# A change to a kernel

A Trainium2 kernel in raw Bass for eight cores. Each change is traced through the code before it is run; then its result is given, and at the end why.

## The inputs

From the reference program:

~~~python
D_MODEL = 1024
BATCH = 8
SEQ = 4096
DEPTH = 1
DA_HEADS = 4
DA_V_DIM = D_MODEL // (2 * DA_HEADS)
DA_HEAD_DIM = DA_V_DIM // 2
A_QK = DA_HEADS * 2 * DA_HEAD_DIM
A_V = DA_HEADS * DA_V_DIM
Q_BLOCK = 128
GLA_HEADS = 4
GLA_DV = D_MODEL // (2 * GLA_HEADS)
GLA_DK = GLA_DV // 2
B_QK = GLA_HEADS * GLA_DK
B_V = GLA_HEADS * GLA_DV
GLA_GATE_RANK = 16
GLA_TAU = 16.0
GLA_CHUNK = 64
RMS_EPS = 1e-6
SPLITS = (A_QK, A_QK, A_V, A_V,
          B_QK, B_QK, B_V, B_V, GLA_GATE_RANK,
          D_MODEL, D_MODEL)
D_IN = sum(SPLITS)
kernel_name = 'hybrid_diffattn_gla_gated_merge'
def setup_inputs(seed: int = 0) -> dict:
    key = jax.random.key(seed)
    ks = jax.random.split(key, 16)
    L = DEPTH
    nrm = jax.random.normal
    f32 = jnp.float32
    return {
        'x': nrm(ks[0], (BATCH, SEQ, D_MODEL), f32),
        'g_pre': 1.0 + 0.05 * nrm(ks[1], (L, D_MODEL), f32),
        'w_in': nrm(ks[2], (L, D_MODEL, D_IN), f32) * D_MODEL ** -0.5,
        'lam_q1': 0.1 * nrm(ks[3], (L, DA_HEAD_DIM), f32),
        'lam_k1': 0.1 * nrm(ks[4], (L, DA_HEAD_DIM), f32),
        'lam_q2': 0.1 * nrm(ks[5], (L, DA_HEAD_DIM), f32),
        'lam_k2': 0.1 * nrm(ks[6], (L, DA_HEAD_DIM), f32),
        'g_sub_a': 1.0 + 0.05 * nrm(ks[7], (L, DA_V_DIM), f32),
        'w_alpha': nrm(ks[8], (L, GLA_GATE_RANK, B_QK), f32) * GLA_GATE_RANK ** -0.5,
        'b_alpha': 0.1 * nrm(ks[9], (L, B_QK), f32),
        'g_sub_b': 1.0 + 0.05 * nrm(ks[10], (L, GLA_DV), f32),
        'w_up_a': nrm(ks[11], (L, A_V, D_MODEL), f32) * A_V ** -0.5,
        'w_up_b': nrm(ks[12], (L, B_V, D_MODEL), f32) * B_V ** -0.5,
        'w_out': nrm(ks[13], (L, D_MODEL, D_MODEL), f32) * D_MODEL ** -0.5,
        'g_post': 1.0 + 0.05 * nrm(ks[14], (L, D_MODEL), f32),
    }
~~~

## The kernel

This version passes the check below. Parts that the changes do not touch are left out, as marked.

~~~python
import math
from contextlib import ExitStack
import numpy as np
import ml_dtypes
import concourse.bass as bass
import concourse.mybir as mybir
from concourse.bass_utils import run_bass_kernel_spmd
F32 = mybir.dt.float32
BF16 = mybir.dt.bfloat16
AF = mybir.ActivationFunctionType
ALU = mybir.AluOpType
AX = mybir.AxisListType
# ... lines 13 to 23 left out
NSLOT = 7
# ... lines 25 to 42 left out
QKV = ["QA0", "QA1", "KA0", "KA1", "VA0", "VA1"]
# ... lines 44 to 60 left out
def last_group(i):
    nm, t = LOADS[i]
    p = int(nm[-1])
    return {"QA": ("q", t, 2 * p + 1), "KA": ("k", t, 2 * p + 1), "VA": ("v", t, 3), "ZA": ("za", t, 3), "VB": ("vb", t, 3),
# ... lines 65 to 74 left out
NCONV = sum(8 if PIECES[nm][0] == "fm" else 4 for nm in PIECES)
def conv_by(n):
    return "act" if n % 2 == 1 else "dve"
# ... lines 78 to 84 left out
XROWS = x_rows()
MODEL_ENGINES = ("pe", "act", "dve", "pool", "sp")
LATENCY = {"pe": 0.144, "act": 0.025, "dve": 0.025, "pool": 0.07, "sp": 0.04}
# ... lines 88 to 97 left out
class ModelEngine:
    def __init__(self, model, name):
        self.model = model
        self.name = name
        self.now = 7.3
# ... lines 103 to 107 left out
    def wait_ge(self, *event):
        self.settle()
        self.need = max(self.need, self.model.time_of(event))
    def on(self, part, *event):
        part.need = max(part.need, self.model.time_of(event))
# ... lines 113 to 118 left out
    def settle(self):
        p = self.last
        if p is None:
            return
        self.last = None
        start = max(self.now, p.need + LATENCY[self.name])
        end = start + p.time
        self.now = end - 0.06
        if self.name == "pe":
            self.now, end = end, end + 0.166
        elif self.name == "sp":
            self.now = start + 0.43
            self.model.dma = max(self.model.dma, start + 1.0) + p.time
            end = self.model.dma + 0.9
        self.since = start
        for e in p.events:
            self.model.when[e] = end
# ... lines 136 to 142 left out
    def activation(self, out, in_, func, scale=1.0, bias=0.0, accum_out=None):
# ... lines 144 to 146 left out
        staged = 0.13 if func == AF.Copy and in_.dtype == F32 else 0.0
        return self.part(0.065 + 0.00104 * out.free_size() + load + staged + (0.09 if accum_out is not None else 0.0))
# ... lines 149 to 174 left out
class Model:
    def __init__(self):
        self.when = {}
# ... lines 178 to 180 left out
    def queue(self, engine):
        return engine
    def inc(self, part, sem, *events, by=1):
        part.events += events
    def time_of(self, event):
        return self.when.get(event, 0.0)
    def run(self, name, *args):
        for e in MODEL_ENGINES:
            if name in self.does[e]:
                self.does[e][name](*args)
                self.engines[e].settle()
    def now(self, e):
        return self.engines[e].now
    def late(self, events):
        events = [e for n in events for e in ([n] if isinstance(n, tuple) else n())]
        return max([self.when.get(e, self.now("pe") + 50.0) + LATENCY["pe"] - self.now("pe") for e in events] + [0.0])
# ... lines 197 to 203 stand in the diff
    chains = []
    def chain_off(key, *steps):
        chains.append([key, list(steps), None])
    def advance(c):
        _, _, fn = c[1].pop(0)
        c[2] = None
        if not c[1]:
            chains.remove(c)
        fn()
    def is_due(c):
        e, needs, _ = c[1][0]
        t = now("pe")
        if any(n not in model.when for n in needs):
            return False
        if e == "pe":
            return model.late(needs) <= 0.0 and bank_late(1) <= 0.0
        if max([model.when[n] for n in needs] + [0.0]) > max(t, now(e)):
            return False
        if c[2] is None:
            c[2] = t
        return now(e) <= t + SLACK or t > c[2] + PATIENCE
    def run_due():
        again = True
        while again:
            again = False
            for c in list(chains):
                if c in chains and is_due(c):
# ... lines 231 to 236 stand in the diff
                while len(c[1]) > left:
                    advance(c)
    idle = ["f0", "f1", "q0", "q1", "q2"]
    uses = {b: 0 for b in idle}
    def bank_time(b):
        return model.time_of(("free", b, uses[b] - 1))
    def bank_late(n):
        return max(sorted(bank_time(b) for b in idle)[n - 1] + LATENCY["pe"] - now("pe"), 0.0) if len(idle) >= n else 99.0
    def take():
        b = min(idle, key=bank_time)
        idle.remove(b)
        uses[b] += 1
        return b, uses[b] - 1
    def give(bn):
        idle.append(bn[0])
    def once():
        bn = take()
        give(bn)
        return bn
    xs = {"loaded": 0, "limit": 1, "extra": False}
# ... lines 257 to 259 left out
    def x_free(i):
        if i < 7:
            return i
        for k in (0, 1, 2) + ((7,) if xs["extra"] and i < len(XROWS) - 8 else ()):
            if k not in x_owner:
                return k
        return None
    def x_load(done=None):
        if done is not None:
            del x_owner[done]
        while xs["loaded"] < min(len(XROWS), xs["limit"]):
            i = xs["loaded"]
            k = x_free(i)
            if k is None:
                return
            x_owner[k] = i
            x_slot[i] = k
            put("x_load", i, k, x_before.get(k))
# ... lines 278 to 289 stand in the diff
            i = XROWS.index(g, i + 1)
        assert i < xs["loaded"]
        return i
    def x_limit(n):
        xs["limit"] = n
        x_load()
    ring = {"loaded": 0, "used": 0}
    pend = []
    owed = {}
    count = {"stage": 0, "conv": 0}
    def stage_piece(i):
        nm = LOADS[i][0]
        parts = []
        for part in range(4):
            n = count["stage"]
            count["stage"] += 1
            put("stage_load", i, part, n)
            for half in range(2 if PIECES[nm][0] == "fm" else 1):
                parts.append(("conv", i, part, half, n))
        return parts + [("owe", i)]
    def run_part(p):
        if p[0] == "owe":
            owed[p[1] % NSLOT] = [0, p[1]]
        else:
            put(*p, count["conv"])
            count["conv"] += 1
    def flush(keep):
        while len(pend) > keep:
            for p in pend.pop(0)[1]:
                run_part(p)
    def store(slot):
        put("w_store", owed.pop(slot)[1])
    def convert():
        while pend and mode["ahead"]:
            p = pend[0][1][0]
            if p[0] == "conv":
                e = conv_by(count["conv"])
                landed = model.time_of(("staged", p[4]))
                if landed > max(now(e), now("pe")) or now(e) > now("pe") + SLACK and now("pe") < landed + PATIENCE:
                    return
            run_part(pend[0][1].pop(0))
            if not pend[0][1]:
                pend.pop(0)
    def tick():
        convert()
        if mode["calm"]:
# ... lines 336 to 339 left out
    def w_next():
        i = ring["loaded"]
        if i >= len(LOADS):
            flush(0)
            return
        if i % NSLOT in owed:
            store(i % NSLOT)
        if FIRST[LOADS[i][0]] == i:
            flush(3)
            pend.append((i, stage_piece(i)))
        else:
            put("w_load", i)
        ring["loaded"] += 1
    def acquire(nm):
        i = ring["used"]
        assert LOADS[i][0] == nm and i < ring["loaded"], nm
        while pend and pend[0][0] <= i:
            flush(len(pend) - 1)
        ring["used"] += 1
        return i
    def weights_in(names):
        def events():
            i = ring["used"]
            res = []
            for j in range(i, i + len(names)):
                res += [("conv", c) for q in convs_of(j) for c in q] if FIRST[LOADS[j][0]] == j else [("w_load", j)]
            return res
        return events
    def release(n=1):
        for _ in range(n):
            w_next()
    def chain(n, group, evict, needs, more=(), cost=0.26):
        st = {}
        def part(lo, hi):
            def f():
                if lo == 0:
                    st["b"] = take()
                group(lo, hi, *st["b"])
                if hi == n:
                    evict(*st["b"])
                    give(st["b"])
                    tick()
            return f
        if n <= 4:
            return [(cost * n, part(0, n), needs, 1)]
        return [(cost * 4, part(0, 4), needs, 1), (cost * (n - 4), part(4, n), more, 0)]
    def then(units, fn):
        c, f0, needs, banks = units[-1]
        return units[:-1] + [(c, lambda: (f0(), fn()), needs, banks)]
    def before(units, fn, *more):
        c, f0, needs, banks = units[0]
        return [(c, lambda: (fn(), f0()), [*needs, *more], banks)] + units[1:]
    def run_units(units):
        for u in units:
            u[1]()
            run_due()
# ... lines 396 to 399 left out
    def fm_piece(kind, t, nm, p, ev):
        st = {}
        units = []
        for jj in range(2):
            j = 2 * p + jj
            units += fm_chain((kind, t, j), t, jj, lambda: st["i"], lambda *b, j=j: put(ev, t, j, *b))
        return then(before(units, lambda: st.update(i=acquire(nm)), weights_in([nm])), release)
    def tm_row(kind, t, s, loads_of, ev):
        return chain(8, lambda lo, hi, *b: put("tm", (kind, t, s), t, s, *loads_of(), lo, hi, *b), lambda *b: put(ev, t, s, *b), [("hT", 4 * t + s)])
    def tm_chunk(kind, t, names, ev):
        st = {}
        units = []
        for s in range(4):
            units += tm_row(kind, t, s, lambda: st["i"], ev)
        return then(before(units, lambda: st.update(i=[acquire(n) for n in names]), weights_in(names)), lambda: release(2))
    x_of = {}
    def a_stat(t, s):
        g = 4 * t + s
        x_of[g] = x_take(g)
        put("a_stat", g, x_of[g], x_slot[x_of[g]])
    def a_var(t, s):
        put("a_var", 4 * t + s)
    def a_norm(t, s):
        g = 4 * t + s
        put("a_norm", g, x_of[g], x_slot[x_of[g]])
        x_load(x_slot[x_of[g]])
    def a_tr(t, s):
        put("a_tr", 4 * t + s, *once())
    def rows_done(t):
        for s in range(4):
            finish("row", t, s)
    def u_qkv(t):
        return (before(fm_piece("q", t, "QA0", 0, "q_out"), lambda: rows_done(t)) + fm_piece("q", t, "QA1", 1, "q_out") + fm_piece("k", t, "KA0", 0, "k_out")
                + fm_piece("k", t, "KA1", 1, "k_out") + tm_chunk("v", t, QKV[4:6], "v_out"))
    def step(c, *args):
        return (c, lambda: put(*args), (), 0)
    def bstep(c, needs, *args):
        return (c, lambda: put(*args, *once()), needs, 1)
    def u_glaproj(t):
        u_lr = chain(8, lambda lo, hi, *b: put("lr", t, lo, hi, *b), lambda *b: put("lr_out", t, *b), rows_in(t), cost=0.08)
# ... lines 440 to 442 left out
        alpha = before(alpha, lambda: finish("fin", t - 1, 1), *stored(1))
        def decays():
            chain_off(("decay", t), ("act", [("gl_exp", t, 1)], lambda: put("soft", t)),
                      ("dve", [("gl", t, 0), *stored(2)], lambda: (finish("fin", t - 1, 2), put("scan", t, 0))),
                      ("dve", [("gl", t, 1)], lambda: put("scan", t, 1)),
                      ("act", [("cum", t, 0), *stored(3)], lambda: (finish("fin", t - 1, 3), put("decay", t, 0))),
                      ("act", [("cum", t, 1)], lambda: put("decay", t, 1)), ("dve", [("eb", t, 1)], lambda: put("decay2", t)))
        alpha = then(alpha, decays)
# ... lines 451 to 453 left out
        return u_lr, vbu[0:2] + alpha + vbu[2:] + zbu + before(qku, lambda: finish("decay", t), ("eblast", t))
    def core_units(t, k, scrap):
        def sums(s):
            chain_off(("ew", t, s), ("pool" if scrap else "dve", [("o", t, s)], lambda: put("g_ew", t, s, scrap)),
                      ("dve", [("o_squares", t, s) if scrap else ("o_sums", s)], lambda: put("g_ew1", t, s, scrap)),
                      ("pool", [("rstdb", t, s)], lambda: (finish("ew", t, s - 1) if s else finish("ew", t - 1, 3), put("g_ew2", t, s))),
                      ("pe", [("gtB", t, s)], lambda: put("g_tr", t, s, *once())))
# ... lines 461 to 463 left out
        for s in range(4):
            core += [bstep(0.45 * k, [("khT", t, 1)], "g_at", t, s)]
            core += before([bstep(0.46 * k, [("ATs", t, s), ] + ([("stbf", t if s else t - 1, (s - 1) % 4)] if t + s else [])
                                   + ([("gtB", t, s - 2)] if s > 1 else []), "g_o", t, s)],
                           lambda s=s: finish("ew", t, s - 2, left=1))
            core += then([bstep(0.2 * k, [("khat", t)], "g_s", t, s)], lambda s=s: sums(s))
        return core
    def heads_done(t):
        for h in range(4):
            finish("head", t, h)
    def u_e(t):
        last = t == LAST
        order = []
        for p in range(4):
            st = {}
            gates = []
            own = last and p % 2 == 0
            for j in range(2):
                jj = 2 * p + j
                for nm in ("a", "b"):
                    u = fm_chain(("g" + nm, t, jj), t, j, lambda st=st, nm=nm: st[nm],
                                 lambda *b, nm=nm, jj=jj, own=own: put("gate_out", t, nm, jj, own, *b))
                    if j == 0:
                        u = before(u, lambda st=st, nm=nm, p=p: st.update({nm: acquire(f"G{nm.upper()}{p}")}), weights_in([nm]))
                    gates += u
            gates = then(gates, lambda: release(2))
            ups = {}
            for j in range(2):
                jj = 2 * p + j
                for nm in ("a", "b"):
                    u = chain(4, lambda lo, hi, *b, st=st, nm=nm, jj=jj: put("up", nm, t, jj, st["u"], *b),
                              lambda *b, nm=nm, jj=jj, own=own: put("up_out", nm, t, jj, own, *b),
                              [("gaT", t, k) for k in range(4)] if nm == "a" else [("gbT", t, 3)])
                    if j == 0 and nm == "a":
                        u = before(u, lambda st=st, p=p: (heads_done(t), st.update(u=acquire(f"U{p}"))), weights_in("U"))
                    if nm == "b":
                        u = before(u, lambda: finish("ew", t, 3))
                    if j == 1 and nm == "b":
                        u = then(u, release)
                    ups[nm, j] = u
            if p == 0:
                units = ups["a", 0] + ups["a", 1] + ups["b", 0] + ups["b", 1]
            else:
                units = ups["a", 0] + ups["b", 0] + ups["a", 1] + ups["b", 1]
            order.append((gates, units))
# ... lines 509 to 512 left out
    def u_f(t):
        units = []
        st = {}
# ... lines 516 to 519 left out
        for s in range(4):
            for hh in range(2):
                u = chain(8, lambda lo, hi, *b, s=s, hh=hh: put("wo", t, s, hh, st["i"], lo, hi, *b),
                          lambda *b, s=s, hh=hh: put("wo_out", t, s, hh, *b), [("yT", t, k) for k in range(4)],
                          [("yT", t, k) for k in range(4, 8)])
                if s == 0 and hh == 0:
                    u = before(u, lambda: st.update(i=[acquire(f"WO{i}") for i in range(4)]), weights_in(range(4)))
                if hh == 0:
                    u = before(u, lambda s=s: xr.update({s: x_take(4 * t + s, True)}))
                else:
                    u = then(u, lambda s=s: chain_off(("fin", t, s), ("dve", [("ssz", t, s, 1)], lambda: put("f_stat", t, s)),
                                                       ("dve", [("rstdz", 4 * t + s), ("x", xr[s])], lambda: fin(s))))
                if s == 3 and hh == 0:
                    u = before(u, lambda: finish("fin", t, 0), ("out", t, 0))
                units += u
        units = then(units, lambda: release(4))
        return units
    def stage_units(t):
# ... lines 538 to 544 stand in the diff
            f = u_f(t - 1)
            u_lr = before(u_lr, lambda: finish("ew", t - 1, 3))
            rest = body + f[:-8] + u_lr + f[-8:] + gproj
            if t == 1:
                segments = [(head + za, core_units(0, 1.0, False)), (rest, [])]
            else:
                segments = [(before(head, lambda: finish("ew", t - 1, 3, left=2), ("g_ew1", t - 1, 3)) + za + rest, [])]
        if t == LAST:
            segments.append((last_e[0][:4], core_units(t, 1.0, True)))
        elif t >= 1:
            segments.append((u_qkv(t + 1), core_units(t, 1.0, True)))
        return segments
    def scores(t, h, kb):
        todo = [(k, m, *take()) for k in (kb, kb + 1) for m in range(2)]
        put("scores", t, h, kb, todo)
        for e in todo:
            give(e[2:])
    def pv(t, h, kb):
# ... lines 563 to 568 stand in the diff
        if r == 3:
# ... lines 570 to 577 stand in the diff
            gone = [0.0, 0.0]
            while main or side:
                ahead = done[1] / length[1] - done[0] / length[0]
                far = [gone[0] / max(parts[0], 0.1), 0.6 * gone[1] / max(parts[1], 0.1)]
                choice = [(max(-ahead, 0.0) * DRIFT, 0, attend)] if attend else []
                for k, units in ((0, main), (1, side)):
                    if units:
                        choice.append((max(ahead, 0.0) * DRIFT + max(far[k] - far[1 - k], 0.0) * SIDE if main and side else max(ahead, 0.0) * DRIFT,
                                       k + 1, units))
                def waits(c):
                    u = c[2][0]
                    wait = max(model.late(u[2]), bank_late(u[3]) if u[3] else 0.0)
                    if u[3] == 4:
                        wait += max(now("act") - now("pe") - wait - BACKLOG, 0.0)
# ... lines 592 to 599 stand in the diff
                    done[0] += u[0]
                else:
                    done[1] += u[0]
                    gone[best[1] - 1] += u[0]
                run_due()
        run_units(attend)
    st = {}
    def get(*names):
        for nm in names:
            st[nm] = acquire(nm)
    def pro_fm(kind, t, nm):
        p = int(nm[2])
        units = []
# ... lines 613 to 621 stand in the diff
    w_next()
# ... lines 623 to 693 stand in the diff
    for t in range(NT):
        if t == 2:
            xs["extra"] = True
        if t == 3:
            put("ones", 1)
        if t == 7:
            put("ones", 2)
        attend = []
        for h in range(4):
            for kb in range(0, 4 * t + 4, 2):
                def products(p):
                    sums = [("free", 1, 4 * p[0] + p[1] - 1)] if p[2] == 0 and p[0] + p[1] > 0 else []
                    return 0.45, lambda: pv(*p), sums + [("P", *p, m) for m in range(2)], 0
                if prev:
                    attend.append(products(prev[0]))
                attend.append((0.85, lambda h=h, kb=kb: scores(t, h, kb), [("KT", kb // 4, h), ("QT", t, h)], 4))
                if prev:
                    attend[-1:] = then(attend[-1:], products(prev[1])[1])
                prev = [(t, h, kb), (t, h, kb + 1)]
        run_stage(attend, stage_units(t))
        if t == 0:
            put("constants", 2)
            x_limit(len(XROWS))
    pv(*prev[0])
    pv(*prev[1])
    mode["tail"] = True
    run_units(last_e[0][4:] + last_e[1] + u_f(LAST))
    for s in range(4):
        finish("fin", LAST, s)
    put("ends")
    return plan
DMA_SEMS = ([f"stg{i}" for i in range(NSTG)] + [f"w_store{i}" for i in range(NSLOT)] + [f"w_load{i}" for i in range(NSLOT)]
            + [f"const{i}" for i in range(3)] + [f"x{i}" for i in range(8)] + [f"out{i}" for i in range(3)])
ENGINE_SEMS = ["pe_group", "pe_scores", "pe_heads", "act_exp", "act_out", "dve_out", "pool_out"]
class Counts:
    def __init__(self, known):
        self.known = known
        self.value = {}
        self.count = {}
        self.sems = {}
    def inc(self, ins, sem, *events, by=1):
        ins.then_inc(self.sems[sem], by)
        self.count[sem] = self.count.get(sem, 0) + by
        for e in events:
            assert e not in self.value, e
            self.value[e] = (sem, self.count[sem])
    def queue(self, engine):
        return Queue(engine, self)
    def at(self, event):
        return self.known[event] if self.known else ("act_out", 1)
class Queue:
# ... lines 745 to 748 left out
    def wait_ge(self, *event):
        sem, value = self.counts.at(event)
        if self.held.get(sem, 0) < value:
            self.engine.wait_ge(self.counts.sems[sem], value)
            self.held[sem] = value
    def on(self, ins, *event):
        sem, value = self.counts.at(event)
        if self.held.get(sem, 0) < value:
# ... lines 757 to 759 left out
def _build(known=None):
# ... lines 761 to 780 left out
    with ExitStack() as es:
# ... lines 782 to 787 left out
        wring = SB("wring", [128, NSLOT, PCOL], BF16)
# ... lines 789 to 791 left out
        hb = [SB(f"hb{i}", [128, 1024], BF16) for i in range(2)]
# ... lines 793 to 799 left out
        gtA = [SB(f"gtA{i}", [128, 4, 128], BF16) for i in range(2)]
# ... lines 801 to 807 left out
        PT = [SB(f"PT{i}", [128, 2, 512], BF16) for i in range(2)]
        ztmp = SB("ztmp", [128, 512], F32)
        oaf = SB("oaf", [128, 4, 128], F32)
        tmpo = SB("tmpo", [128, 8, 128], F32)
# ... lines 812 to 831 left out
        rstda = SB("rstda", [128, 16], F32)
# ... lines 833 to 848 left out
        tmpo_h = tmpo[:].rearrange("p (a m) c -> p a m c", m=2)
        V_rows = V[:].rearrange("p a b c -> p (a b c)")
        XBUF = ([xb[i][:] for i in range(3)] + [scr[:, 2 * i:2 * i + 2, :].rearrange("p a b -> p (a b)") for i in range(3)]
                + [tmpo[:].rearrange("p a b -> p (a b)"), V_rows[:, 28 * 520:28 * 520 + 2048].bitcast(F32)])
# ... lines 853 to 860 left out
        for nm in ENGINE_SEMS + DMA_SEMS:
            counts.sems[nm] = es.enter_context(nc.semaphore(nm))
# ... lines 863 to 865 left out
        def conv_io(i, part, half, n_stage):
            kind = PIECES[LOADS[i][0]][0]
            base = wring[:, i % NSLOT, :]
# ... lines 869 to 879 left out
        def tensor_program(engine, C):
# ... lines 881 to 884 left out
            def weights(i, part):
# ... lines 886 to 888 left out
                for c in convs_of(i)[part]:
                    pe.wait_ge("conv", c)
            def fm(key, t, jj, i, lo, hi, b, n):
# ... lines 892 to 895 left out
                for k in range(lo, hi):
                    weights(i, k // 2)
                    c = k * 256 + jj * 128
                    mm = engine.matmul(out=BANK[b][:, :], lhsT=wring[:, i % NSLOT, c:c + 128], rhs=hT[t % 2][:, k, :], start=k == 0,
# ... lines 900 to 902 left out
            def tm(key, t, s, i0, i1, lo, hi, b, n):
# ... lines 904 to 906 left out
                for k in range(lo, hi):
                    i, kk = (i0, i1)[k // 4], k % 4
                    weights(i, kk)
                    mm = engine.matmul(out=BANK[b][:, :], lhsT=hT[t % 2][:, k, s * 128:(s + 1) * 128],
                                       rhs=wring[:, i % NSLOT, kk * 512:(kk + 1) * 512], start=k == 0, stop=k == 7)
                if hi == 8:
                    inc(mm, "pe_group", ("full", b, n), ("mm",) + key)
            def up(nm, t, jj, i, b, n):
# ... lines 915 to 918 left out
                for k in range(4):
# ... lines 920 to 924 left out
                    mm = engine.matmul(out=BANK[b][:, :], lhsT=wring[:, i % NSLOT, c:c + 128], rhs=src[:, k, :], start=k == 0, stop=k == 3)
                inc(mm, "pe_group", ("full", b, n), ("mm", "u" + nm, t, jj))
            def wo(t, s, hh, i4, lo, hi, b, n):
                if lo == 0:
                    bank_free(b, n)
                for k in range(lo, hi):
# ... lines 931 to 934 left out
                    mm = engine.matmul(out=BANK[b][:, :], lhsT=yT[:, k, s * 128:(s + 1) * 128], rhs=wring[:, i % NSLOT, c:c + 512],
# ... lines 936 to 938 left out
            def lr(t, lo, hi, b, n):
                if lo == 0:
                    bank_free(b, n)
                    pe.wait_ge("setup")
# ... lines 943 to 955 left out
            def a_tr(g, b, n):
                bank_free(b, n)
                if g == 0:
                    pe.wait_ge("const", 0)
                pe.wait_ge("hb", g)
                v = bview(b)
                for kc in range(8):
                    mm = engine.transpose(out=v[:, kc, :], in_=hb[g % 2][:, kc * 128:(kc + 1) * 128], identity=ident[:])
                inc(mm, "pe_group", ("full", b, n), ("mm", "a_tr", g))
            def scores(t, h, kb, todo):
# ... lines 966 to 975 left out
                for k, m, b, n in todo:
                    r = k - 4 * t
                    if r >= 0:
                        pe.wait_ge("const", 1)
# ... lines 980 to 982 left out
            def pv(t, h, kb):
# ... lines 984 to 986 left out
                for m in range(2):
                    pe.wait_ge("P", t, h, kb, m)
                    for a in range(max(r, 0), 4):
# ... lines 990 to 993 left out
                        mm = engine.matmul(out=poa[bank][:, lo:lo + 129], lhsT=PT[kb % 2][:, m, a * 128:(a + 1) * 128], rhs=V[:, kb, h, 0:129],
# ... lines 995 to 1002 left out
            def p4(t, h, b, n):
                bank_free(b, n)
                pe.wait_ge("gtA", t, h)
                v = bview(b)
                for a in range(4):
                    mm = engine.transpose(out=v[:, a, :], in_=gtA[h % 2][:, a, :], identity=ident[:])
# ... lines 1009 to 1053 left out
            does = {"fm": fm, "tm": tm, "up": up, "wo": wo, "lr": lr, "alpha": alpha, "a_tr": a_tr, "scores": scores, "pv": pv, "p4": p4,
                    "g_khat": g_khat, "g_at": g_at, "g_o": g_o, "g_s": g_s, "g_tr": g_tr}
            return does
        def scalar_program(engine, C):
            act, inc = C.queue(engine), C.inc
            def setup():
                ins = act.on(engine.activation(out=lams[:, 2:4], in_=lams[:, 0:2], func=AF.Exp), "lam_sums")
                inc(ins, "act_out", ("lam_exps",))
            def conv(i, part, half, n_stage, n):
                if conv_by(n) != "act":
                    return
                dst, src, sc = conv_io(i, part, half, n_stage)
                if i >= NSLOT:
                    act.wait_ge("mm", *last_group(i - NSLOT))
                    if FIRST[LOADS[i - NSLOT][0]] == i - NSLOT:
                        act.wait_ge("w_store", i - NSLOT)
                if PIECES[LOADS[i][0]][0] == "up":
                    act.wait_ge("setup")
                elif sc is not None:
                    act.wait_ge("const", 0)
# ... lines 1074 to 1084 stand in the diff
                if g % 2 == 1:
                    ins = act.on(engine.activation(out=hT[g // 4 % 2][:, :, (g % 4) * 128:(g % 4 + 1) * 128], in_=bview(b), func=AF.Copy),
                                 "full", b, n)
                    inc(ins, "act_out", ("free", b, n), ("hT", g))
            def silu(kind, t, s, b, n):
                if kind == "zb":
                    act.wait_ge("sz", "zb" if s else "za", t, (s - 1) % 4)
                elif (t, s) == (0, 0):
                    act.wait_ge("setup")
                else:
                    act.wait_ge("sz", "za" if s else "zb", t if s else t - 1, (s - 1) % 4)
                ins = act.on(engine.activation(out=ztmp[:], in_=BANK[b][:, :], func=AF.Tanh, scale=0.5), "full", b, n)
                inc(ins, "act_out", ("tanh", kind, t, s))
            def za_out(t, s, b, n):
                silu("za", t, s, b, n)
            def zb_out(t, s, b, n):
                silu("zb", t, s, b, n)
            def alpha(t, c, b, n):
                if t == 0:
                    act.wait_ge("setup")
# ... lines 1105 to 1122 left out
            def gate_out(t, nm, jj, own, b, n):
                if own and jj >= 4 or not own and jj >= (6 if t == LAST else 2):
                    act.wait_ge("yT", t, jj - (4 if t == LAST else 2))
                elif not own:
# ... lines 1127 to 1139 left out
            def scores(t, h, kb, todo):
                for k, m, b, n in todo:
# ... lines 1142 to 1145 left out
                    ins = act.on(engine.activation(out=PT[k % 2][:, m, c0:512], in_=BANK[b][:, c0:512], func=AF.Exp,
                                                   bias=SLOPES[h] * (128.0 * r - 129.0), scale=1.0), "full", b, n)
                    inc(ins, "act_exp", ("free", b, n), ("P", t, h, k, m))
            does = {"setup": setup, "conv": conv, "a_stat": a_stat, "a_tr": a_tr, "za_out": za_out, "zb_out": zb_out, "alpha": alpha,
                    "soft": soft, "decay": decay, "gate_out": gate_out, "wo_out": wo_out, "scores": scores}
            return does
        def vector_program(engine, C):
            dve, inc = C.queue(engine), C.inc
            def ones(part):
                lo, hi = ((0, 16), (16, 28), (28, 32))[part]
                if part == 1:
                    dve.wait_ge("conv", NCONV - 1)
# ... lines 1158 to 1160 left out
            def setup():
                dve.wait_ge("const", 1)
# ... lines 1163 to 1177 left out
                inc(ins, "dve_out", ("setup",))
                ones(0)
            def conv(i, part, half, n_stage, n):
                if conv_by(n) != "dve":
                    return
                dst, src, sc = conv_io(i, part, half, n_stage)
                if i >= NSLOT:
                    dve.wait_ge("mm", *last_group(i - NSLOT))
                    if FIRST[LOADS[i - NSLOT][0]] == i - NSLOT:
                        dve.wait_ge("w_store", i - NSLOT)
                if sc is None:
                    ins = engine.tensor_scalar(out=dst, in0=src, scalar1=0.5, scalar2=None, op0=ALU.mult)
                else:
                    dve.wait_ge("const", 0)
                    ins = engine.tensor_scalar(out=dst, in0=src, scalar1=sc, scalar2=1.0, op0=ALU.mult, op1=ALU.mult)
                inc(dve.on(ins, "staged", n_stage), "dve_out", ("conv", n))
            def a_var(g):
                ins = dve.on(engine.tensor_scalar(out=rs[:, g:g + 1], in0=ss[:, g:g + 1], scalar1=1.0 / D, scalar2=EPS, op0=ALU.mult,
                                                  op1=ALU.add), "ss", g)
                inc(ins, "dve_out", ("rs", g))
            def a_norm(g, i, k):
                if g >= 2:
                    dve.wait_ge("mm", "a_tr", g - 2)
                dve.wait_ge("x", i)
                ins = dve.on(engine.tensor_scalar(out=hb[g % 2][:], in0=XBUF[k], scalar1=rstd[:, g:g + 1], scalar2=None, op0=ALU.mult),
                             "rstd", g)
                inc(ins, "dve_out", ("hb", g), ("x_done", i))
            def a_tr(g, b, n):
                if g % 2 == 0:
                    ins = dve.on(engine.tensor_copy(out=hT[g // 4 % 2][:, :, (g % 4) * 128:(g % 4 + 1) * 128], in_=bview(b)), "full", b, n)
                    inc(ins, "dve_out", ("free", b, n), ("hT", g))
# ... lines 1209 to 1215 left out
            def v_out(t, s, b, n):
                if (t, s) == (0, 0):
                    dve.wait_ge("const", 0)
# ... lines 1219 to 1222 left out
            def silu(kind, dst, t, s, b, n):
                ins = dve.on(engine.scalar_tensor_tensor(out=dst[:, s, :], in0=ztmp[:], scalar=1.0, in1=BANK[b][:, :], op0=ALU.add,
                                                         op1=ALU.mult), "tanh", kind, t, s)
                inc(ins, "dve_out", ("free", b, n), ("sz", kind, t, s))
            def za_out(t, s, b, n):
                if t > 0:
                    dve.wait_ge("gtA", t - 1, 3)
                silu("za", szA, t, s, b, n)
# ... lines 1231 to 1235 left out
            def scan(t, c):
                if t > 0:
                    dve.wait_ge("out", t - 1, 2)
                else:
                    dve.wait_ge("const", 1)
# ... lines 1241 to 1270 left out
            def g_at(t, s, b, n):
                if (t, s) == (0, 0):
                    dve.wait_ge("const", 1)
# ... lines 1274 to 1288 left out
            def g_ew(t, s, scrap):
                if scrap:
# ... lines 1291 to 1298 left out
            def g_ew1(t, s, scrap):
                sl = slice(s * 4, (s + 1) * 4)
                if scrap:
# ... lines 1302 to 1309 left out
                inc(ins, "dve_out", ("rsb", t, s), *([] if scrap else [("g_ew1", t, s)]))
# ... lines 1311 to 1318 left out
            def wo_out(t, s, hh, b, n):
                if s == 3:
                    dve.wait_ge("out", t, 0)
                if t == 0 and s == 0:
                    dve.wait_ge("const", 2)
# ... lines 1324 to 1342 left out
            def evac(t, h, bank):
# ... lines 1344 to 1349 left out
                for m in range(2):
                    first = (i0 + m) % 2
                    k = len(range(first, n, 2))
                    rows, sums = slice(i0 + first, i0 + n, 2), rz[:, i0 + first:i0 + n:2].unsqueeze(2).to_broadcast([128, k, 128])
                    if m == 0:
                        engine.tensor_tensor(out=tmpo[:, rows, :], in0=src[:, first:n:2, 0:128], in1=sums, op=ALU.mult)
                    else:
                        ins = engine.scalar_tensor_tensor(out=tmpo[:, rows, :], in0=src[:, first:n:2, 0:128], scalar=lams[:, 4:5], in1=sums,
                                                          op0=ALU.mult, op1=ALU.mult)
                inc(ins, "dve_out", ("free", bank, 4 * t + h), ("tmpo", t, h, bank))
            def p2r(t, h):
                c4 = slice(h * 4, h * 4 + 4)
                ins = dve.on(engine.reduce_sum(out=ssa[:, c4], in_=tmpo[:, 0:4, :], axis=AX.X), "oa_squares", t, h)
# ... lines 1363 to 1366 left out
            def p4(t, h, b, n):
# ... lines 1368 to 1370 left out
            does = {"ones": ones, "setup": setup, "conv": conv, "a_var": a_var, "a_norm": a_norm, "a_tr": a_tr, "q_out": q_out,
                    "k_out": k_out, "v_out": v_out, "za_out": za_out, "zb_out": zb_out, "lr_out": lr_out, "scan": scan, "decay2": decay2,
# ... lines 1373 to 1376 left out
        def pool_program(engine, C):
# ... lines 1378 to 1383 left out
            def a_var(g):
                if g == 0:
                    pool.wait_ge("clear")
                ins = pool.on(engine.tensor_tensor(out=rstd[:, g:g + 1], in0=rs[:, g:g + 1], in1=lams[:, 5:6], op=ALU.pow), "rs", g)
                inc(ins, "pool_out", ("rstd", g))
# ... lines 1389 to 1417 left out
            def g_ew2(t, s):
                o = eb[s % 2].rearrange("p (h c) -> p h c", h=4)
                sl = slice(s * 4, (s + 1) * 4)
                pool.wait_ge("sz", "zb", t, s)
# ... lines 1422 to 1441 left out
            def p1(t, h):
                if 4 * t + h > 0:
                    pool.wait_ge("gtA", t if h else t - 1, (h - 1) % 4)
                ins = pool.on(engine.tensor_tensor(out=oaf[:], in0=tmpo_h[:, :, 0, :], in1=tmpo_h[:, :, 1, :], op=ALU.add), "tmpo", t, h, 2)
# ... lines 1446 to 1454 left out
            def p3(t, h):
# ... lines 1456 to 1459 left out
                pool.wait_ge("sz", "za", t, 3)
# ... lines 1461 to 1468 left out
        def sync_program(engine, C):
            sp, inc = C.queue(engine), C.inc
            def constants(part):
# ... lines 1472 to 1476 left out
            def x_load(i, k, before):
                g = XROWS[i]
                if before is None and k == 7:
                    sp.wait_ge("conv", NCONV - 1)
                    sp.wait_ge("conv", NCONV - 2)
# ... lines 1482 to 1485 left out
            def stage_load(i, part, n):
# ... lines 1487 to 1489 left out
                if n >= NSTG:
                    for c in stage_readers[n - NSTG]:
                        sp.wait_ge("conv", c)
# ... lines 1493 to 1506 left out
            def w_store(i):
                for c in convs_of(i)[3][-1:] + [convs_of(i)[3][-1] - 1]:
                    sp.wait_ge("conv", c)
                inc(engine.dma_start(out=wsc[PID[LOADS[i][0]]], in_=wring[:, i % NSLOT, :]), f"w_store{i % NSLOT}", ("w_store", i), by=16)
            def w_load(i):
                if FIRST[LOADS[i - NSLOT][0]] == i - NSLOT:
                    sp.wait_ge("w_store", i - NSLOT)
# ... lines 1514 to 1521 left out
            def conv(i, part, half, n_stage, n):
# ... lines 1523 to 1529 left out
        model = Model()
# ... lines 1531 to 1591 left out
~~~

## The check

Each version is built for the chip and then run in the instruction-level simulator with its race detector on. The run must end, and the outputs must be finite and agree with the reference within bounds. A version can fail by a data race, a semaphore race, a deadlock, NaN or inf, wrong values, a read of memory that it has not written, or a refusal by the build. The simulator fills memory that was never written with NaN and refuses most reads of bytes that still belong to an earlier tile.

## Change 1, to the kernel above

~~~diff
--- before.py
+++ after.py
@@ -197,7 +197,7 @@
 def schedule(model):
     plan = []
     now = model.now
-    mode = {"calm": False, "ahead": False, "tail": False}
+    mode = {"calm": False, "ahead": False, "tail": False, "opening": False}
     def put(*step):
         plan.append(step)
         model.run(*step)
@@ -231,6 +231,10 @@
                     advance(c)
                     again = True
         convert()
+        while mode["opening"] and ring["loaded"] < NSLOT and len(pend) < 4:
+            w_next()
+            if ring["loaded"] == 6:
+                x_limit(8)
     def finish(*key, left=0):
         for c in list(chains):
             if c[0] == key:
@@ -278,12 +282,17 @@
             x_before[k] = i
             xs["loaded"] += 1
             g = XROWS[i]
-            if g >= 8 and XROWS.index(g) == i:
+            if XROWS.index(g) == i:
                 t, s = g // 4, g % 4
                 chain_off(("row", t, s),
-                          ("act", [("x", i)], lambda t=t, s=s: (finish(*(("row", t, s - 2) if s >= 2 else ("row", t - 1, s + 2))), a_stat(t, s))),
+                          ("act", [("x", i)], lambda t=t, s=s: (earlier_row(t, s), a_stat(t, s))),
                           ("dve", [("ss", g)], lambda t=t, s=s: a_var(t, s)), ("dve", [("rstd", g)], lambda t=t, s=s: a_norm(t, s)),
                           ("pe", [("hb", g)], lambda t=t, s=s: a_tr(t, s)))
+    def earlier_row(t, s):
+        if s >= 2:
+            finish("row", t, s - 2)
+        elif t:
+            finish("row", t - 1, s + 2)
     def x_take(g, again=False):
         i = XROWS.index(g)
         if again:
@@ -538,7 +547,7 @@
         za = tm_chunk("za", t, Z_PIECES, "za_out")
         u_lr, gproj = u_glaproj(t)
         if t == 0:
-            segments = [(za + u_lr + gproj, [])]
+            segments = [(pro_qkv(1), []), (before(za, lambda: rows_done(1)) + u_lr + gproj, [])]
         else:
             head, body = u_e(t - 1)
             za = before(za, lambda: finish("head", t - 1, 3, left=1), ("gtA", t - 1, 3))
@@ -563,6 +572,8 @@
         r = kb - 4 * t
         put("pv", t, h, kb)
         if r >= 1:
+            if (t, h, r) == (0, 0, 1):
+                rows_done(1)
             if r == 1:
                 finish("head", t if h else t - 1, (h - 1) % 4, left=2)
             put("evac", t, h, r - 1)
@@ -570,8 +581,31 @@
             chain_off(("head", t, h), ("pool", [("tmpo", t, h, 2)], lambda: put("p1", t, h)),
                       ("pool", [("oaf", t, h)], lambda: put("p2", t, h)), ("dve", [("oa_squares", t, h)], lambda: put("p2r", t, h)),
                       ("pool", [("rstda", t, h)], lambda: put("p3", t, h)), ("pe", [("gtA", t, h)], lambda: put("p4", t, h, *once())))
+    def pass_time(wait):
+        first = None
+        for c in chains:
+            e, needs, _ = c[1][0]
+            if all(n in model.when for n in needs):
+                at = max([model.when[n] for n in needs] + [0.0])
+                at = max(at + LATENCY["pe"], now("pe") + bank_late(1)) if e == "pe" else max(at, now(e))
+                if first is None or at < first[0]:
+                    first = (at, c)
+        if pend and mode["ahead"]:
+            p = pend[0][1][0]
+            at = max(model.time_of(("staged", p[4])), now(conv_by(count["conv"]))) if p[0] == "conv" else 0.0
+            if first is None or at < first[0]:
+                first = (at, None)
+        if first is None or first[0] >= now("pe") + wait:
+            return False
+        if first[1] is not None:
+            advance(first[1])
+        else:
+            run_part(pend[0][1].pop(0))
+            if not pend[0][1]:
+                pend.pop(0)
+        return True
     def run_stage(attend, segments):
-        length = [sum(u[0] for u in attend), sum(u[0] for m, s in segments for u in m + s)]
+        length = [sum(u[0] for u in attend) + 0.1, sum(u[0] for m, s in segments for u in m + s)]
         done = [0.0, 0.0]
         for main, side in segments:
             parts = [sum(u[0] for u in main), sum(u[0] for u in side)]
@@ -592,8 +626,13 @@
                     if u[3] == 4 and all(units[0][3] for units in (main, side) if units):
                         first = now("pe") + wait + 0.45
                         wait += max(min(bank_late(5) + now("pe"), max(first, now("act")) + 0.75) - first - 0.2, 0.0)
+                    wait_of[c[1]] = wait
                     return c[0] + wait
+                wait_of = {}
                 best = min(choice, key=waits)
+                if wait_of[best[1]] > 3.0 and pass_time(wait_of[best[1]]):
+                    run_due()
+                    continue
                 u = best[2].pop(0)
                 u[1]()
                 if best[1] == 0:
@@ -613,9 +652,16 @@
         for jj in range(2):
             j = 2 * p + jj
             units += fm_chain((kind, t, j), t, jj, lambda: st[nm], lambda *b, j=j: put(kind + "_out", t, j, *b))
-        return units
-    def v_row(t, s):
-        run_units(tm_row("v", t, s, lambda: (st["VA0"], st["VA1"]), "v_out"))
+        return units if t else before(units, lambda: get(nm), weights_in([nm]))
+    def pro_qkv(t):
+        rows = [tm_row("v", t, s, lambda: (st["VA0"], st["VA1"]), "v_out") for s in range(4)]
+        q = pro_fm("q", t, "QA0") + pro_fm("q", t, "QA1")
+        k = pro_fm("k", t, "KA0") + pro_fm("k", t, "KA1")
+        if t == 0:
+            rows[0] = before(rows[0], lambda: get("VA0", "VA1"), weights_in(["VA0", "VA1"]))
+            return sum(rows, []) + q + k
+        return then(sum(rows, []), lambda: release(2)) + then(q, lambda: release(2)) + then(k, lambda: release(2))
+    mode["ahead"] = True
     x_load()
     put("constants", 0)
     put("clear")
@@ -623,71 +669,15 @@
     w_next()
     x_limit(4)
     w_next()
-    x_limit(6)
-    a_stat(0, 0)
-    a_var(0, 0)
-    a_norm(0, 0)
-    get("VA0")
-    a_tr(0, 0)
-    get("VA1")
-    w_next()
+    put("constants", 1)
+    chain_off(("setup",), ("dve", [("const", 1)], lambda: put("setup")))
+    mode["opening"] = True
+    run_stage([], [(pro_qkv(0), [])])
+    while ring["loaded"] < NSLOT:
+        w_next()
     x_limit(8)
-    w_next()
-    w_next()
-    put("constants", 1)
-    v_row(0, 0)
-    a_stat(0, 1)
-    a_var(0, 1)
-    a_norm(0, 1)
-    a_stat(0, 2)
-    a_var(0, 2)
-    a_tr(0, 1)
-    a_norm(0, 2)
-    v_row(0, 1)
-    a_stat(0, 3)
-    a_var(0, 3)
-    a_tr(0, 2)
-    a_norm(0, 3)
-    v_row(0, 2)
-    a_tr(0, 3)
-    v_row(0, 3)
-    get("QA0")
-    mode["ahead"] = True
-    q00 = pro_fm("q", 0, "QA0")
-    run_units(q00[0:2])
-    a_stat(1, 0)
-    a_var(1, 0)
-    run_units(q00[2:])
-    a_norm(1, 0)
-    a_stat(1, 1)
-    a_var(1, 1)
-    a_tr(1, 0)
-    a_norm(1, 1)
-    get("QA1")
-    w_next()
-    q01 = pro_fm("q", 0, "QA1")
-    run_units(q01[0:2])
-    a_tr(1, 1)
-    v_row(1, 0)
-    a_stat(1, 2)
-    a_var(1, 2)
-    run_units(q01[2:])
-    a_norm(1, 2)
-    v_row(1, 1)
-    a_stat(1, 3)
-    a_var(1, 3)
-    a_tr(1, 2)
-    a_norm(1, 3)
-    v_row(1, 2)
-    a_tr(1, 3)
-    v_row(1, 3)
-    release(2)
-    run_units(pro_fm("q", 1, "QA0") + pro_fm("q", 1, "QA1"))
-    release(2)
-    put("setup")
-    get("KA0", "KA1")
-    run_units(pro_fm("k", 0, "KA0") + pro_fm("k", 0, "KA1") + pro_fm("k", 1, "KA0") + pro_fm("k", 1, "KA1"))
-    release(2)
+    mode["opening"] = False
+    finish("setup")
     mode["calm"] = True
     prev = []
     last_e = u_e(LAST)
@@ -1074,11 +1064,11 @@
                 ins = act.on(engine.activation(out=dst, in_=src, func=AF.Copy, scale=0.5 if sc is None else sc), "staged", n_stage)
                 inc(ins, "act_out", ("conv", n))
             def a_stat(g, i, k):
-                if g >= 8:
+                if g >= 4:
                     act.wait_ge("mm", "a_tr", g - 2)
                 elif g % 4:
                     act.wait_ge("ss", g - 1)
-                scrap = PT[g // 4][:].rearrange("p a b -> p (a b)") if g < 8 else hb[g % 2][:]
+                scrap = PT[0][:].rearrange("p a b -> p (a b)") if g < 4 else hb[g % 2][:]
                 ins = act.on(engine.activation(out=scrap, in_=XBUF[k], func=AF.Square, accum_out=ss[:, g:g + 1]), "x", i)
                 inc(ins, "act_out", ("ss", g))
             def a_tr(g, b, n):
~~~

### Trace

**Step 1. Hunks in order.**
- `mode` gains `"opening"`.
- `run_due` gains a loop calling `w_next()` while `ring["loaded"] < NSLOT and len(pend) < 4`, with `x_limit(8)` at six: ring slots, staging, x slots.
- `x_load` makes a row chain for every first load, not only `g >= 8`; `earlier_row` guards `t - 1`.
- `stage_units(0)` gets a first segment `pro_qkv(1)`; `rows_done(1)` goes before `za`.
- `pv` calls `rows_done(1)` at `(0, 0, 1)`.
- `pass_time` is new; `run_stage` adds 0.1 to a length and may pass time instead of issuing a unit.
- `pro_fm` acquires its piece when `t == 0`; `pro_qkv` replaces `v_row`; `ahead` is true from the start.
- The hand-written opening becomes one `run_stage`; `setup` becomes a chain.
- `a_stat`: wait on `a_tr` from `g >= 4`; scrap is `PT[0]` for `g < 4`, otherwise `hb[g % 2]`.

**Step 2. Ring accounting.** Old `w_next` calls: two, then one after `x_limit(4)`, then three, then one after `get("QA1")`, making 7; three `release(2)` make 13. New: three before the stage, filling to `NSLOT = 7` in the loop or the closing `while`, then six releases in `pro_qkv(1)`: 13. The acquire order was VA0, VA1, QA0, QA1, KA0, KA1. `pro_qkv(0)` chains rows, then q, then k, so it is the same and `LOADS[i][0] == nm` holds.

Is `i < ring["loaded"]` kept? VA0, VA1 and QA0 are indices 0 to 2, with three loaded. QA1 is index 3: after the first unit `pend` holds at most QA0 of the first three, so `run_due` admits 3, 4 and 5 at the latest then. `x_limit(8)` fires at six. When QA0 leaves `pend`, index 6 loads. The assertion holds.

**Step 3. Staging and conversions.** Could earlier conversion renumber `conv` events? `pend` is a FIFO, and `convert`, `flush` and `pass_time` all take `pend[0][1][0]`, so `count["conv"]` follows load order. The new loop needs `len(pend) < 4` before a call, and `w_next` keeps `flush(3)`, so there are at most four pieces, as before. For i = 7, `release` follows the last V row of t = 1, so `act.wait_ge("mm", *last_group(i - NSLOT))` names a group already in the plan. `acquire` leaves no part of piece 0 pending, so its `owe` has run by then.

**Step 4. Do rows precede their readers on PE?** A V matmul placed before `a_tr` of its row would make PE wait on its own later transpose. The first unit needs `("hT", 0)` and conversions. An unknown event gives `late` about `50.0`, over 3.0, so `pass_time` is tried. Row 0 has `("x", 0)` known since `x_load`; each advance makes the next need known: `ss`, `rstd`, `hb`, `hT`. Its candidate time must be under `now("pe") + 50`, which early loads meet.

Middle trip: row 2 of t = 0 needs `("hT", 2)`, and x row 2 is loaded by `x_limit(4)`. Last: t = 1, s = 3 needs `("hT", 7)`, x index 7. `x_free(7)` needs slot 0, 1 or 2; `a_norm` of row 0 calls `x_load(0's slot)` and frees one, so row 7's chain exists after `x_limit(8)`. Q and K follow all V rows, by which time every `hT` of the block is written. Each passed trip removes one chain step or conversion, so the loop ends.

**Step 5. Order among row chains.** `a_stat(g)` for g = 1, 2, 3 waits `("ss", g - 1)`. Could row 3 run before row 2? Chains stand in load order, x times ascend, `run_due` scans in list order, and `pass_time` replaces only on strict `<`. `earlier_row(0, 2)` finishes row 0; `(1, 0)` finishes row 2; `(1, 1)` finishes row 3; `(0, 0)` and `(0, 1)` call nothing. So `a_stat(4)` is planned after `a_tr(2)`, and its wait is on an earlier step.

**Step 6. The scrap buffers.** For g = 4 ACT writes `hb[0]`. DVE wrote it in `a_norm(2)` and PE read it in `a_tr(2)`; `act.wait_ge("mm", "a_tr", g - 2)` orders both. DVE's `a_norm(4)` then waits `rstd`, which follows `ss`, the end of the ACT write. For g = 5, `hb[1]` and `a_tr(3)`; for g = 7, `hb[1]` and `a_tr(5)`. The dropped `ss g - 1` wait guarded one shared scrap; neighbours now use different halves, and g against g - 2 is ordered through the transpose.

`PT[0]` for g < 4 is kept serial by the `ss` wait. The first exponent into `PT[0]` waits `full` of a score group, which needs QT and KT, hence `hT(3)`, hence `ss(3)`. Rows 4 to 7 now run beside attention of block 0, and they no longer touch PT, which exponents fill and `pv` reads. That closes the most dangerous overlap.

**Step 7. x buffers aliased with attention storage.** `XBUF[6]` is `tmpo`, and `evac` writes `tmpo`. The first `evac` comes at r = 1, h = 0, after `rows_done(1)` in `pv`. DVE's `a_norm(6)` precedes it on DVE and waits for the ACT read through `rstd` and for the DMA through `x`; the same engine's later `evac` writes `tmpo` only after its own wait on `rz`, whose increment comes after this read. Slots 3 to 5 lie in `scr`; `before(za, lambda: rows_done(1))` puts every read before the gate and decay work. Uses of `scr` in left-out lines cannot be checked.

**Step 8. Banks.** Five are idle. `rows_done(1)` inside `pv` calls `once()`, while a half-issued main chain holds at most one, since segment one has no side; scores give theirs back before returning. A transpose between halves of a group takes a different bank, so the zero region of the open group, which the Trainium skill's PSUM page bounds to its own bank, is untouched.

**Step 9. Setup.** It formerly preceded K. Now it is due once `("const", 1)` lands; `constants` 1 is issued after three pieces and four x rows, before pieces 3 to 6, so it should land before KA conversions. `finish("setup")` runs before `stage_units(0)`, so `silu`'s, `lr`'s and the `up` conversions' waits name an earlier event. The scratch of setup (lines 1163 to 1177) and waits in `k_out` are left out; the printed lines show no conflict. The V columns that `ones(0)` writes are disjoint from the value columns and, by its bounds, are blocks 0 to 15, below slot 7's block 28.

**Step 10. Python paths.** `length[0]` would be zero with empty `attend`; 0.1 prevents the division. `wait_of` is bound before `min` calls `waits`. `get` and `st` exist when the lambdas run. `finish("setup")` matches key `("setup",)`. `last_group` for the shared pieces still names the last use, since `pro_qkv(1)` is the last reader before each release.

**Step 11. Weighing.** No fault is established. The riskiest new access is ACT's square scrap in `hb[g % 2]` for rows 4 to 7, closed by the wait on `a_tr(g - 2)`; next is `tmpo`, closed by `rows_done(1)` ahead of `evac`. What remains open is setup's unseen scratch and unseen users of `scr`, where a data race would be the likeliest failure. The forecast is a pass.

Verdict before the run: it passes the check (chance of passing: 77 in 100).

### Result

The version deadlocked.

~~~text
DeadlockException: Deadlock detected!
simulate(): machine quiescent with 7 timeline(s) still parked — deadlock:
  Core 0: PL waits for DVE, DVE waits for PE, PE waits for PL.
  Core 0: PL is stuck at I-16888 (EventSemaphore, just before kernel.py:1453): dve_out (Sem105) is 87 and must be >= 95. DVE I-15216 (TensorCopy, kernel.py:1358) would add 1, but DVE is stuck at it; 1152 more instructions would add to it.
  Core 0: DVE is stuck at I-15216 (TensorCopy, kernel.py:1358): pe_group (Sem100) is 33 and must be >= 34. PE I-457 (Matmult, kernel.py:998) would add 1, but comes 4 instructions after I-453, where PE is stuck; 734 more instructions would add to it.
  Core 0: PE is stuck at I-453 (EventSemaphore, just before kernel.py:998): pool_out (Sem106) is 13 and must be >= 14. PL I-16889 (TensorTensor, kernel.py:1453) would add 1, but comes 1 instruction after I-16888, where PL is stuck; 447 more instructions would add to it.
  Core 0: SP is stuck at I-17578 (EventSemaphore, just before kernel.py:1496): dve_out (Sem105) is 87 and must be >= 89. DVE I-15216 (TensorCopy, kernel.py:1358) would add 1, but DVE is stuck at it; 1152 more instructions would add to it.
  Core 0: ACT is stuck at I-13069 (Activation, kernel.py:1086): pe_group (Sem100) is 33 and must be >= 35. PE I-457 (Matmult, kernel.py:998) would add 1, but comes 4 instructions after I-453, where PE is stuck; 734 more instructions would add to it.
~~~

## Trying a fix

Pool at 1453 (old 1463, in `p3`) wants `dve_out` 95, at 87; DVE at 1358, in `p4`, wants `pe_group` 34; PE at 998, the `p4` transposes, wants `pool_out` 14. The Pool wait is likely `pool.wait_ge("sz", "za", t, 3)`, probably of head 0. Segment `pro_qkv(1)` now precedes `za`, so attention finishes a head first. `p3` needs only `rstda`, and the model times an unplanned event as 0.0, so `gtA` looks ready and `p4` enters PE and DVE before `za_out(t, 3)`. A repair must plan `za_out(t, 3)` before `p3`. Delaying `p3` alone lets `p1` of the next head overtake the `gtA` it awaits, also through `left=2`; that needs order too. Moving `za` ahead would upset slot releases.

~~~diff
--- before.py
+++ after.py
@@ -576,10 +576,12 @@
                 rows_done(1)
             if r == 1:
+                finish("head", *divmod(4 * t + h - 2, 4), left=1)
                 finish("head", t if h else t - 1, (h - 1) % 4, left=2)
             put("evac", t, h, r - 1)
         if r == 3:
-            chain_off(("head", t, h), ("pool", [("tmpo", t, h, 2)], lambda: put("p1", t, h)),
+            gated = [("gtA", *divmod(4 * t + h - 1, 4))] if t + h else []
+            chain_off(("head", t, h), ("pool", [("tmpo", t, h, 2), *gated], lambda: put("p1", t, h)),
                       ("pool", [("oaf", t, h)], lambda: put("p2", t, h)), ("dve", [("oa_squares", t, h)], lambda: put("p2r", t, h)),
-                      ("pool", [("rstda", t, h)], lambda: put("p3", t, h)), ("pe", [("gtA", t, h)], lambda: put("p4", t, h, *once())))
+                      ("pool", [("rstda", t, h), ("sz", "za", t, 3)], lambda: put("p3", t, h)), ("pe", [("gtA", t, h)], lambda: put("p4", t, h, *once())))
     def pass_time(wait):
         first = None
@@ -614,5 +616,5 @@
                 ahead = done[1] / length[1] - done[0] / length[0]
                 far = [gone[0] / max(parts[0], 0.1), 0.6 * gone[1] / max(parts[1], 0.1)]
-                choice = [(max(-ahead, 0.0) * DRIFT, 0, attend)] if attend else []
+                choice = [(max(-ahead, 0.0) * DRIFT, 0, attend)] if attend and all(n in model.when for n in attend[0][2] if n[0] == "sz") else []
                 for k, units in ((0, main), (1, side)):
                     if units:
@@ -697,5 +699,6 @@
                 if prev:
                     attend.append(products(prev[0]))
-                attend.append((0.85, lambda h=h, kb=kb: scores(t, h, kb), [("KT", kb // 4, h), ("QT", t, h)], 4))
+                gate = [("sz", "za", t, 3)] if h == 2 and kb > 4 * t else []
+                attend.append((0.85, lambda h=h, kb=kb: scores(t, h, kb), [("KT", kb // 4, h), ("QT", t, h)] + gate, 4))
                 if prev:
                     attend[-1:] = then(attend[-1:], products(prev[1])[1])
~~~

`p3` now enters the plan only after `za_out(t, 3)`, and `p1` only after the previous `p3`. The forced path finishes that `p3` first, and the attention unit that would force it is held while main units remain, so it cannot run before the gate. Main units up to `za` need no later attention, so the hold ends. Risks are left-out waits, such as reuse of `gtA[h % 2]`, and a race in setup's scratch or `scr` that the deadlock hid. Chance of passing: 77 in 100.

The patched version passed the check.

The run confirms that the deadlock is gone in the simulator; the patched version was not run on a chip. It cures the fault but can give up overlap of head 2 with the work before `za`. No hunk was tested alone. The forecast's "held while main units remain" is false: the hold ends once `("sz", "za", t, 3)` is planned. `g_ew2` waits on `sz` for `zb`, a need its step also omits; segment order covers it.

## Why change 1 failed

The deciding rule is from the Trainium skill: the Pool and Vector queues are FIFO and TensorE's matmuls keep program order, so no engine can pass a wait to reach the step that would meet it. Before the change, `za` opened the only segment of block 0; that placement, and no listed need, kept it ahead of `p3`. A chip would hang as well (not run).

The trace in hindsight. No step followed the "head" chain. Step 1 recorded that `pro_qkv(1)` becomes the first segment, but later steps used that hunk only for `rows_done(1)`, the releases, the order of rows and the count of banks. Steps 7 and 8 looked at `pv` for `tmpo` and banks and did not mention `p1` to `p4`. Comparing the printed wait of `p3` with the needs of its chain step would have shown the gap.

Step 4 asked the right question, whether PE could wait on its own later step, but only for rows. Step 11 ranked a data race as the likeliest failure; a deadlock should have headed the list. Its account of what remained open was also false, since it left out the printed wait of `p3`. The row, ring and scrap checks are not contradicted by the run of the patched version, which keeps those parts of the change.

To carry over. When a change moves work later in a planned order, list every wait on that work's events and check that each waiting step names the event among its needs and that no `finish` can force it ahead of them, or that the planned order still puts the event first, above all where the planner counts an unplanned event as already met.
